# A change to a kernel

A Trainium2 kernel in raw Bass. Each change is traced through the code before it is run; then its result is given, and at the end why.

## The inputs

From the reference program:

~~~python
D_MODEL = 1024
BATCH = 1
SEQ = 256
DEPTH = 2
MIX_WIDTH = D_MODEL
GDN_HEADS = 4
GDN_HEAD_DIM = 128
GDN_WIDTH = GDN_HEADS * GDN_HEAD_DIM
GDN_CONV = 4
GDN_CHUNK = 64
NSA_HEADS = 8
NSA_KV_HEADS = 2
NSA_HEAD_DIM = 64
NSA_WIDTH = NSA_HEADS * NSA_HEAD_DIM
NSA_KV_WIDTH = NSA_KV_HEADS * NSA_HEAD_DIM
CMP_LEN = 32
CMP_STRIDE = 16
CMP_HIDDEN = 2 * NSA_HEAD_DIM
SEL_BLOCK = 64
N_SELECT = 16
WINDOW = 512
Q_BLOCK = 128
ROPE_THETA = 500000.0
ROT_DIM = NSA_HEAD_DIM // 4
D_FF = 2816
N_ADA = 9
NORM_EPS = 1e-6
IN_SIZES = (3 * GDN_WIDTH, GDN_WIDTH, GDN_HEADS, GDN_HEADS,
            NSA_WIDTH, NSA_KV_WIDTH, NSA_KV_WIDTH, NSA_KV_WIDTH,
            NSA_KV_WIDTH, NSA_KV_WIDTH, NSA_KV_WIDTH, 3 * NSA_HEADS)
IN_WIDTH = sum(IN_SIZES)
N_MIXERS = 2
N_META = 16
BLOCK = 128
EPS = 1e-6
NEG_INF = -1e30
FOX_HEADS = 16
FOX_HEAD_DIM = D_MODEL // FOX_HEADS
FOX_IN = 3 * D_MODEL + FOX_HEADS
FOX_FORGET_BIAS = 2.0
HG_HEADS = 8
HG_KEY_DIM = 128
N_GROUPS = 4
TOP_K = 2
def setup_inputs(seed=0):
    out = dict(first_inputs(seed))
    for name, value in second_inputs(seed + 1).items():
        if name != "x":
            out[name + "_2"] = value
    return out
def setup_inputs(seed=0):
    import zlib
    import numpy as np
    out = dict(_drawn_inputs(seed))
    spreads = {}
    factors = {'norm_g': 2.789,
     'gdn_norm_g': 5.031,
     'cmp_pe_k': 4.696,
     'nsa_norm_g': 4.081,
     'fox_norm_2': 3.613,
     'fox_b_f_2': 2.75,
     'fox_q_norm_2': 4.021,
     'fox_k_norm_2': 7.068,
     'hg_norm_2': 3.996,
     'hg_b_f_2': 64.0,
     'hg_lb_logits_2': 2.976,
     'hg_o_norm_2': 14.468,
     'moe_b_grp_2': 23.765,
     'moe_b_rt_2': 16.221,
     'moe_norm_2': 6.003}
    for name, (base, spread) in spreads.items():
        noise = np.random.default_rng([zlib.crc32(name.encode()), seed]).standard_normal(out[name].shape)
        drawn = base * np.exp(spread * noise) if base else spread * noise
        out[name] = jnp.asarray(drawn.astype(out[name].dtype))
    for name, factor in factors.items():
        out[name] = (out[name] * factor).astype(out[name].dtype)
    return out
~~~

## The kernel

This version passes the check below. Parts that the changes do not touch are left out, as marked.

~~~python
from contextlib import ExitStack
import numpy as np
import concourse.bass as bass
from concourse import mybir
P = 128
D = 1024
KC = D // P
T1 = 256
META = 16
T2 = T1 + META
DEPTH = 2
NADA = 9 * D // P
# ... lines 13 to 15 left out
NE = 32
W = 64
SLOTS = 2 * T2
GROUPS, PER_GROUP = 4, 8
# ... lines 20 to 24 left out
RING = 8
COLS = 256
SLAB = KC * COLS
NEG = -1e30
KT2 = ((0, META), (META, P), (META + P, P))
# ... lines 30 to 32 left out
HI_RING = 6
I32 = mybir.dt.int32
U32 = mybir.dt.uint32
ALU = mybir.AluOpType
ACT = mybir.ActivationFunctionType
X_AXIS = mybir.AxisListType.X
def layout(items):
    at, out = 0, {}
    for name, width in items:
        out[name] = (at, width)
        at += width
# ... lines 44 to 50 stand in the diff
                    ("moe_g", 2 * KC), ("a_log", DEPTH * GH), ("dt", DEPTH * GH), ("moe_b", DEPTH * 36),
                    ("fox_bf_row", FOXH), ("w2k", DEPTH * 64), ("w2v", DEPTH * 64), ("pek", DEPTH * 16),
                    ("pev", DEPTH * 16), ("wf", KC * FOXH), ("wr", DEPTH * KC * 36)])
# ... lines 54 to 60 left out
    for at, layer, first in (((0, 0), 0, ADA_PART), ((0, 1), 1, 0), ((1, 0), 1, ADA_PART)):
# ... lines 62 to 71 left out
    for st in stages:
# ... lines 73 to 139 left out
        for i, slab in ((1, 11), (2, 12)):
# ... lines 141 to 155 left out
    jobs, read, n = [], [], {"act": 0, "dve": 0}
    for st in stages:
# ... lines 158 to 166 left out
    for st in stages:
# ... lines 168 to 173 left out
        elif st[0] in ("mix", "fox", "hg"):
# ... lines 175 to 187 left out
    part = lambda w, i, at=0: rows(w[:, at + i * COLS:at + (i + 1) * COLS], KC)
# ... lines 189 to 239 left out
    return np.ascontiguousarray(np.concatenate([parts[n] for n in VEC], axis=1))
def const_pack():
# ... lines 242 to 255 left out
    out["levT"] = np.concatenate([m.T for m in lev], axis=1)
    out["cneg"] = np.concatenate([np.where(16 * np.arange(NCMP)[None] + 31 <= t0 + q, 0.0, NEG) for t0, _ in KT1], axis=1)
    d = r % 64
# ... lines 259 to 264 stand in the diff
    return np.ascontiguousarray(np.concatenate([np.asarray(out[n], np.float32) for n in CONST], axis=1))
# ... lines 266 to 283 left out
        assert key not in seen, key
# ... lines 285 to 287 left out
def build(nc, ap, stages, marks):
    plan = slab_plan(stages)
    free = releases(plan)
    with ExitStack() as ctx:
# ... lines 292 to 311 left out
        arena, arena_parts = twice("arena", [P, 21640])
        ps = ctx.enter_context(nc.psum_tensor("ps", [P, 8, 512], F32))
        col = lambda name, i=0, n=1: vec[:, VEC[name][0] + i:VEC[name][0] + i + n]
        cst = lambda name, i=0, n=P: const[:, CONST[name][0] + i:CONST[name][0] + i + n]
        ident, ones, upper = cst("ident"), cst("ones"), cst("upper")
        eps = cst("eps", 0, 1)
        def view(at, *shape, whole=arena):
            n = int(np.prod(shape))
            v = whole[:, at:at + n]
            if len(shape) == 1:
                return v
            names = "abcd"[:len(shape)]
            return v.rearrange(f"p ({' '.join(names)}) -> p {' '.join(names)}", **dict(zip(names, shape)))
        s = {n: sem(n) for n in (
            "consts", "x_in", "pos_in", "cond_ready", "table_ready", "act_chain", "dve_chain",
            "sq_ready", "ss_ready", "rstd_ready", "h_mul", "h_ready", "ada_rows", "ada_acc", "ada_chain", "ada_col", "w_hi", "w_lo",
            "h_hi", "h_lo",
            "up_done", "silu_done", "hid_done", "y_done", "y_added", "proj_done", "proj_act",
# ... lines 330 to 336 stand in the diff
            eng.wait_ge(slot_loaded[i % RING], 16 * (i // RING + 1))
# ... lines 338 to 363 left out
        def stepper(engine, l=None, path="sparse"):
            eng = {"pe": nc.tensor, "act": nc.scalar, "dve": nc.vector}[engine]
            name = (lambda e: e + "_step") if l is None else (lambda e: f"{path}_{e}{l}")
            def mark(ins, *key):
                marks.put(name(engine), key)
                ins.then_inc(s[name(engine)], 1)
            def await_(other, *key):
                eng.wait_ge(s[name(other)], marks.value(name(other), key))
            return mark, await_
        jobs, job_read = job_table(stages)
        written = x_written(stages)
        bank = lambda i, n=512: ps[:, i, 0:n]
        xs = lambda n: x[:, :, T2 - n:T2]
        QI, QO, ZS, NQK, VC, KC2, VT, SMALL = 0, 3108, 6180, 7204, 8996, 9252, 10276, 10788
        UU, PPP, LO = 0, 1024, 2048
        KCMP, HC, VCMP, CB = SMALL + 264, 11108, 11168, 11296
        VB, KBE, KD, DECT, LL, QE, TT, OT, NW, STATE, VN = (11300, 12324, 13348, 14372, 15396, 16420, 17444, 18468,
# ... lines 381 to 396 left out
        before = lambda q, e: sum(j[4] == e for j in jobs[:job_at[q]])
# ... lines 398 to 421 left out
        RT, GT, GTT, GSEL, GBC = 0, 480, 576, 848, 1392
# ... lines 423 to 428 stand in the diff
        def up_at(e, k, hh):
# ... lines 430 to 435 left out
        part = lambda at, *shape: view(at, *shape, whole=arena_parts)
# ... lines 437 to 471 left out
        def _(pe):
# ... lines 473 to 743 left out
            def hg_scan(q):
# ... lines 745 to 793 left out
                for c in range(HGH):
                    await_("act", q, "hosq", c // 4)
# ... lines 796 to 846 stand in the diff
                ysb, ge = view(YSB, 2, 512), view(GE, 2, T2)
                def up_part(e, k):
                    if k == 0:
                        await2("act", "xe", e)
                        if e >= 2:
                            await2("dve", "hte", e - 2)
# ... lines 853 to 867 left out
                def down_part(e):
                    await2("dve", "hide", e)
                    if e:
                        await2("act", "ysb", e - 1)
                    for hh in range(2):
                        slab_here(pe, slab + down_at(e, hh))
                        wt = slab_view(slab + down_at(e, hh), 2)
                        for j in range(2):
                            for dh in range(2):
                                mm = nc.tensor.matmul(ps[W * dh:W * dh + W, 3, :], hide[:, e % 2, j, W * hh:W * hh + W],
                                                      wt[:, j, 512 * dh:512 * dh + 512], start=(hh == 0 and j == 0),
# ... lines 879 to 884 stand in the diff
# ... lines 885 to 887 left out
                        for dh in range(2):
                            rows64 = slice(W * dh, W * dh + W)
# ... lines 890 to 915 stand in the diff
                def up(k):
                    ex, hh = divmod(k, 2)
# ... lines 918 to 935 left out
                def down(k):
# ... lines 937 to 941 left out
                    for d in range(KC):
# ... lines 943 to 947 left out
                        mm.then_inc(s[f"d_y{l}" if d < KC - 1 else "xd"], 1)
# ... lines 949 to 954 left out
                def step(k):
                    if k + 1 < steps:
                        if (k + 1) % 2 == 0:
# ... lines 958 to 965 stand in the diff
# ... lines 966 to 969 left out
                with pe.Fori(0, steps // 8 - 2) as it:
# ... lines 971 to 973 left out
# ... lines 974 to 982 stand in the diff
                    dense_pe(q, l, slab)
                with pe.Else():
                    sparse_pe(q, l, slab)
            summed = [0] * (len(stages) + 1)
            norms_before = [sum(r[0] != "ada" for r in stages[:q]) for q in range(len(stages) + 1)]
            def ss_pair(q, pair):
                n, nb = norm_of(stages[q])[0], norms_before[q]
                pe.wait_ge(s["sq_ready"], 4 * nb + pair + 1)
# ... lines 991 to 1058 left out
            for q, st in enumerate(stages):
# ... lines 1060 to 1130 left out
                elif st[0] == "hg":
# ... lines 1132 to 1135 left out
                    await_("dve", q, "y_hg")
# ... lines 1137 to 1144 stand in the diff
            chain = [0]
            trip = [None]
            def w(name, value, per_trip):
                act.wait_ge(s[name], value if trip[0] is None else trip[0] * per_trip + value)
# ... lines 1149 to 1152 left out
            def split_hi(i):
                m = split_at[i]
                slab_here(act, i)
                if m >= HI_RING:
                    name, value = free[split_slabs[m - HI_RING]]
# ... lines 1158 to 1256 left out
                def copy(n):
                    br, i, j = units[n]
                    _, _, vv, tiles, keys = attn_operands(st, br, i, j)
                    qn = tiles[i][1]
                    await_("pe", q, "turn", n)
                    if n >= 2:
                        await_("pe", q, "pv", n - 2)
                    for e in range(2):
                        c = 0
                        if vv[e][0][1] < P:
                            kn = vv[e][0][1]
                            ins = nc.scalar.copy(pt[0:kn, n % 2, e, 0:qn], ps[0:kn, 4 + e, 0:qn])
                            c = 1
                        if c < len(vv[e]):
                            m = len(vv[e])
                            ins = nc.scalar.copy(pt[:, n % 2, e, c * P:m * P], ps[:, 4 + e, c * P:m * P])
                    mark(ins, q, "pt", n)
# ... lines 1274 to 1332 left out
            def hg_act(q, job, st):
# ... lines 1334 to 1391 left out
                for c in range(KC):
                    await_("pe", q, "hon", c)
# ... lines 1394 to 1414 stand in the diff
                def gather(e):
                    at = act.value_load(expert_at(e), min_val=0, max_val=SLOTS)
                    if e >= 2:
                        act.wait_ge(s["xu"], 2 * NE * l + 2 * (e - 1))
                    mark2(nc.scalar.copy(view(XE, 2, KC, W)[:, e % 2], view(XS, KC, SLOTS + W)[:, :, bass.ds(at, W)]),
                          "xe", e)
                def silu_e(e):
                    act.wait_ge(s["xu"], 2 * NE * l + 2 * e + 2)
                    if e >= 2:
                        await2("dve", "hte", e - 2)
                    mark2(nc.scalar.activation(sile[:, e % 2], ps[:, e % 2, 0:STEP], ACT.Silu), "sile", e)
                def take_y(e):
                    act.wait_ge(s["xd"], 2 * NE * l + 2 * e + 2)
# ... lines 1428 to 1437 stand in the diff
                    if e + 1 < NE:
# ... lines 1439 to 1450 stand in the diff
                def gates(e):
                    w(f"gb_ps{l}", e + 1, 4)
                    nc.scalar.copy(view(GBC, 2, T2)[:, e % 2], bank(6, T2)).then_inc(s[f"gb_ready{l}"], 1)
                def step(k):
# ... lines 1455 to 1458 left out
                    for f in range(2):
# ... lines 1460 to 1466 left out
                        nc.scalar.activation(sil[:, f, 0:T2], bank(f, T2), ACT.Silu).then_inc(s[f"d_silu{l}"], 1)
                await2("pe", "gt")
# ... lines 1469 to 1476 left out
                for k in range(steps - 8, steps):
# ... lines 1478 to 1484 stand in the diff
                    dense_act(q, l)
                with act.Else():
                    sparse_act(q, l)
            def norm_root(q, n_norm, n):
                name, value = written[q]
                nc.scalar.preload_act_table_set("natural_log_exp_and_others")
                for i in range(4):
                    act.wait_ge(s[name], value if name in ("moe_x", "x_in") else value - 6 + 2 * i)
# ... lines 1493 to 1591 left out
        def _(dve):
# ... lines 1593 to 1728 left out
                        mark(nc.vector.tensor_tensor(lo[:, s4], dd[:, s4], m4, ALU.mult), q, "lo", lev, t)
# ... lines 1730 to 1837 left out
                        mark(nc.vector.tensor_tensor(rd, rd, gates, ALU.mult), q, "gden", n)
# ... lines 1839 to 1896 left out
            def hg_dve(q, job):
# ... lines 1898 to 1988 left out
                mark(nc.vector.scalar_tensor_tensor(out=ho, in0=ho, scalar=col("hg_og"), in1=sq[:], op0=ALU.mult,
# ... lines 1990 to 2042 stand in the diff
                ge, tmp, rows4 = view(GE, 2, T2), view(GTMP, 2, T2), view(ROWS, 4, T2)
                def hidden_e(e):
                    await2("act", "sile", e)
                    if e >= 2:
                        await2("pe", "turn", e - 2)
                    mark2(nc.vector.tensor_tensor(hte[:, e % 2], ps[:, e % 2, STEP:2 * STEP], sile[:, e % 2], ALU.mult),
                          "hte", e)
                def take_turn(e):
                    await2("pe", "turn", e)
# ... lines 2052 to 2054 left out
                def gate_rows(e):
# ... lines 2056 to 2058 left out
                        mark2(nc.vector.scalar_tensor_tensor(out=tmp[:, j], in0=rows4[:, j], scalar=cst("slot_id", e, 1),
                                                             in1=rows4[:, 2 + j], op0=ALU.is_equal, op1=ALU.mult),
                              "gtmp", e, j)
                    if e >= 2:
                        await2("pe", "add", e - 2, 3)
                    await2("dve", "gtmp", e, 1)
                    mark2(nc.vector.tensor_tensor(ge[:, e % 2], tmp[:, 0], tmp[:, 1], ALU.add), "ge", e)
                def add(e):
                    for i in range(4):
                        await2("pe", "add", e, i)
                        for dh in range(2):
                            d = 4 * dh + i
                            if e:
# ... lines 2072 to 2078 stand in the diff
                    gate_rows(e)
                    if e + 1 < NE:
                        hidden_e(e + 1)
# ... lines 2082 to 2149 stand in the diff
                    if e >= 2:
                        w(f"gb_ps{l}", e - 1, 4)
                    onehot = ident[0:NE, e:e + 1] if trip[0] is None else ident[0:NE, bass.ds(trip[0] * 4 + e, 1)]
# ... lines 2153 to 2166 left out
                def dense_add(k):
                    for d in range(KC):
# ... lines 2169 to 2174 left out
                        nc.vector.tensor_tensor(x[:, d], bank(4 + d % 2, T2), x[:, d], ALU.add).then_inc(s["moe_x"], 1)
                def step(k):
                    if k + 1 < steps:
                        if (k + 1) % 2 == 0 and (k + 1) // 2 + 1 < NE:
# ... lines 2179 to 2184 stand in the diff
                gated(0)
# ... lines 2186 to 2260 left out
                link(nc.vector.tensor_scalar(ang, ang, cst("invf", 0, 1), None, ALU.mult))
# ... lines 2262 to 2367 left out
~~~

## The check

Each version is built for the chip and then run in the instruction-level simulator with its race detector on. The run must end, and the outputs must be finite and agree with the reference within bounds. A version can fail by a data race, a semaphore race, a deadlock, NaN or inf, wrong values, a read of memory that it has not written, or a refusal by the build. The simulator fills memory that was never written with NaN and refuses most reads of bytes that still belong to an earlier tile.

## Change 1, to the kernel above

~~~diff
--- before.py
+++ after.py
@@ -44,7 +44,7 @@
     return out, at
 CONST, NCONST = layout([("ident", P), ("ones", P), ("upper", P), ("negrow", T2), ("strict", P), ("blk64", P),
                         ("rope", P), ("lev", LEVELS * P), ("levT", LEVELS * P), ("cneg", 2 * NCMP),
-                        ("invf", 1), ("eps", 1), ("iota", SLOTS), ("slot_id", NE), ("sel", 1)])
+                        ("invf", 1), ("eps", 1), ("iota", SLOTS), ("slot_id", NE), ("sel", 1), ("rev", PER_GROUP)])
 VEC, NVEC = layout([("c", KC), ("ada_b", DEPTH * NADA), ("norm_g", DEPTH * 3 * KC), ("final_g", KC),
                     ("conv", DEPTH * 4 * 12), ("gdn_g", DEPTH), ("nsa_g", DEPTH), ("fox_g", KC), ("qg", 1),
                     ("kg", 1), ("hg_g", KC), ("hg_bf", KC), ("hg_lb", 2 * KC), ("hg_og", 1),
@@ -259,6 +259,7 @@
     inv = np.power(np.float32(500000.0), -(d % 8).astype(np.float32) * np.float32(2.0 / ROT))
     out["invf"] = np.where(d < ROT, inv, 0.0)[:, None]
     out["eps"] = np.full((P, 1), 1e-6)
+    out["rev"] = np.broadcast_to(PER_GROUP - np.arange(PER_GROUP)[None], (P, PER_GROUP))
     out["sel"] = (r % 32 == 0)[:, None]
     out["iota"] = np.broadcast_to(np.arange(SLOTS)[None], (P, SLOTS))
     out["slot_id"] = r[:, None] % W + W * np.arange(NE)[None]
@@ -330,7 +331,7 @@
             "proj_dve", "ada_ps", "rope_ready", "out_done", "pe_step", "act_step", "dve_step",
             "xu", "xd", "moe_x",
             *(f"{n}{l}" for l in range(2) for n in ("gb_in", "gb_ps", "gb_ready", "gated", "d_up", "d_silu", "d_hid",
-                                                    "d_y", "dense_pe", "dense_act",
+                                                    "d_y", "dense_pe", "dense_act", "dense_dve",
                                                     "sparse_pe", "sparse_act", "sparse_dve")))}
         slot_loaded = [sem(f"slot{i}_loaded") for i in range(RING)]
         def slab_here(eng, i):
@@ -423,6 +424,11 @@
         MM, OH, POS, PRD, STARTS, CNT, INTS = 1936, 2032, 2224, 2320, 2512, 2544, 2580
         XE, PM, PRQ, ROWS, HTOK, XS, SILE, HTE, HIDE, YSB, GE, GTMP = (2620, 3644, 5276, 5470, 6560, 9632, 14496, 15008,
                                                                         15520, 16032, 17056, 17600)
+        HTLO = 18144
+        LG, SEL, GOH, GCAND, GEXP, EL, ECAND, EL2, TOP1, TOP2 = (RT, RT + 108, RT + 236, RT + 248, RT + 260, RT + 272,
+                                                                RT + 296, RT + 368, RT + 320, RT + 344)
+        GMAX, GIDX, EMAX1, EIDX1, EMAX2, EIDX2, GSUM, PAIR, GDEN = (RT + 204 + 3 * i for i in range(9))
+        POSQ, SLOT, SLQ, GATE = GBC, RT + 392, RT + 398, RT + 404
         most_at = view(INTS, NE + 1).bitcast(I32)[0:1, NE:NE + 1]
         def expert_at(e):
             return view(INTS, NE + 1).bitcast(I32)[0:1, e:e + 1]
@@ -796,51 +802,51 @@
                     if c >= 4:
                         await_("act", q, "hon0", c - 4)
                     mark(nc.tensor.matmul(bank(c % 4, T2), ones, sq[:, c, :], start=True, stop=True), q, "hon", c)
+            def token_rows(q, g):
+                half, t = divmod(g, 3)
+                at, size = KT2[t]
+                if g == 5:
+                    await_("dve", q, "lg")
+                for i in range(4):
+                    mm = nc.tensor.transpose(ps[0:size, g, i * P:(i + 1) * P], h[:, 4 * half + i, at:at + size], ident)
+                mark(mm, q, "htok", g)
             def sort_tokens(q, l):
                 m3 = view(MM, 3, NE)
-                for t, (at, size) in enumerate(KT2):
-                    await_("dve", q, "m", t)
-                for t, (at, size) in enumerate(KT2):
-                    for u in range(t + 1):
-                        un = KT2[u][1]
-                        tri = (upper if u == t else ones)[0:un, 0:size]
-                        mm = nc.tensor.matmul(ps[0:size, 4 + t, 0:NE], tri, m3[0:un, u], start=(u == 0), stop=(u == t))
-                    mark(mm, q, "rank", t)
+                await_("dve", q, "m")
                 for u in range(3):
                     un = KT2[u][1]
                     mm = nc.tensor.matmul(ps[:, 7, 0:NE], ones[0:un], m3[0:un, u], start=(u == 0), stop=(u == 2))
                 mark(mm, q, "count")
-                n = 0
+                for t in range(3):
+                    for u in range(t + 1):
+                        un = KT2[u][1]
+                        mm = nc.tensor.matmul(ps[:, 6, NE * t:NE * t + NE], (upper if u == t else ones)[0:un], m3[0:un, u],
+                                              start=(u == 0), stop=(u == t))
+                mark(mm, q, "rank")
+                for g in range(6):
+                    await_("act", q, "htok", g)
+            def gather(q, half, mark_at, wait_at, banks):
+                hi, lo, pm = part(HTOK, 3, D), part(HTLO, 3, D), part(PM, 3, SLOTS)
+                for t in range(3):
+                    wait_at("dve", q, "pm", half, t)
+                for k in range(KC):
+                    wait_at("dve", q, "lo", 2 + 3 * (k // 4))
+                    if k >= 4:
+                        wait_at("act", q, "xs", half, k - 4)
+                    for t, (at, size) in enumerate(KT2):
+                        for w, rows_of in enumerate((hi, lo)):
+                            mm = nc.tensor.matmul(bank(banks[k % 4], T2), rows_of[0:size, t, k * P:(k + 1) * P],
+                                                  pm[0:size, t, half * T2:(half + 1) * T2], start=(t == 0 and w == 0),
+                                                  stop=(t == 2 and w == 1))
+                    mark_at(mm, q, "xs", half, k)
+            def slot_rows(q):
+                await_("dve", q, "gates")
                 for t, (at, size) in enumerate(KT2):
-                    for b in range(2):
-                        if n >= 4:
-                            await_("act", q, "htok", n - 4)
-                        for i in range(4):
-                            mm = nc.tensor.transpose(ps[0:size, n % 4, i * P:(i + 1) * P], h[:, 4 * b + i, at:at + size],
-                                                     ident)
-                        mark(mm, q, "htok", n)
-                        n += 1
-                htok, pm = view(HTOK, 3, D), view(PM, 3, SLOTS)
-                for i in range(6):
-                    await_("act", q, "htok", i)
-                await_("dve", q, "slots", 2)
-                for t, (at, size) in enumerate(KT2):
-                    for v, c in enumerate((152, 153, 108, 109)):
-                        value = view(RT + 160 * t, 160)[0:size, c:c + 1].to_broadcast([size, P])
+                    for v, c in enumerate((SLQ, SLQ + 1, GATE, GATE + 1)):
+                        value = view(c + 2 * t, 1)[0:size].to_broadcast([size, P])
                         mm = nc.tensor.matmul(ps[:, 4 + v, at:at + size], value, ident[0:size, 0:size],
                                               start=True, stop=True)
-                mark(mm, q, "rows")
-                for t in range(3):
-                    await_("dve", q, "pm", t)
-                for k in range(KC):
-                    for b in range(2):
-                        n = 2 * k + b
-                        if n >= 4:
-                            await_("act", q, "xs", n - 4)
-                        for t, (at, size) in enumerate(KT2):
-                            mm = nc.tensor.matmul(bank(n % 4, T2), htok[0:size, t, k * P:(k + 1) * P],
-                                                  pm[0:size, t, b * T2:(b + 1) * T2], start=(t == 0), stop=(t == 2))
-                        mark(mm, q, "xs", n)
+                return mm
             def sparse_pe(q, l, slab):
                 mark2, await2 = stepper("pe", l)
                 xe, hte, hide = view(XE, 2, KC, W), view(HTE, 2, 2 * P), view(HIDE, 2, 2, P)
@@ -879,6 +885,9 @@
                                                       stop=(hh == 1 and j == 1))
                         mm.then_inc(s["xd"], 1)
                 def combine(e):
+                    if e == 0:
+                        for k in range(4, KC):
+                            await2("act", q, "xs", 1, k)
                     await2("act", "ysb", e)
                     await2("dve", "ge", e)
                     for i in range(4):
@@ -890,26 +899,37 @@
                             mm = nc.tensor.matmul(ps[:, 4 + 2 * (i % 2) + dh, 0:T2], ysb[rows64, e % 2, i * P:(i + 1) * P],
                                                   ge[rows64, e % 2], start=True, stop=True)
                         mark2(mm, "add", e, i)
-                await_("dve", q, "rows")
                 up_part(0, 0)
                 up_part(0, 1)
+                mark2(slot_rows(q), "rows")
                 for e in range(NE):
                     if e + 1 < NE:
                         up_part(e + 1, 0)
                     turn(e)
+                    if e == 0:
+                        await2("dve", "rows")
+                        gather(q, 1, mark2, lambda engine, *key: (await2 if engine == "act" else await_)(engine, *key),
+                               (4, 5, 6, 7))
                     if e + 1 < NE:
                         up_part(e + 1, 1)
                     down_part(e)
                     if e:
                         combine(e - 1)
                 combine(NE - 1)
-            def route(q, l):
+            def route(q, l, h_at):
                 wr = col("wr", l * KC * 36, KC * 36).rearrange("p (k n) -> p k n", k=KC)
-                for t, (at, size) in enumerate(KT2):
-                    for k in range(KC):
-                        mm = nc.tensor.matmul(ps[0:size, 4 + t, 0:36], h[:, k, at:at + size],
-                                              wr[:, k], start=(k == 0), stop=(k == KC - 1))
-                    mark(mm, q, "logits", t)
+                for k in range(KC):
+                    pe.wait_ge(s["h_mul"], h_at + k + 1)
+                    mm = nc.tensor.matmul(ps[0:36, 4, 0:T2], wr[:, k], h[:, k, 0:T2], start=(k == 0), stop=(k == KC - 1))
+                mark(mm, q, "lgt")
+                token_rows(q, 0)
+                await_("act", q, "lgt")
+                for t, at in enumerate((0, META, META + P)):
+                    mm = nc.tensor.transpose(ps[:, 5, 36 * t:36 * t + 36], view(GSEL, T2)[0:36, at:at + P],
+                                             ident[0:36, 0:36])
+                mark(mm, q, "lg")
+                for g in range(1, 6):
+                    token_rows(q, g)
             def dense_pe(q, l, slab):
                 steps = 2 * NE
                 mark2, await2 = stepper("pe", l, "dense")
@@ -958,8 +978,9 @@
                             spread_gates((k + 1) // 2)
                         up(k + 1)
                     down(k)
-                await_("act", q, "xs", 2 * KC - 1)
-                await_("dve", q, "rows")
+                for k in range(4, KC):
+                    await_("act", q, "xs", 0, k)
+                await2("dve", "gt")
                 for t, (at, size) in enumerate(KT2):
                     mm = nc.tensor.transpose(ps[0:NE, 7, at:at + size], view(GT, 3, NE)[0:size, t], ident[0:size, 0:size])
                 mark2(mm, "gt")
@@ -974,9 +995,10 @@
                     trip[0] = None
                 for k in range(steps - 8, steps):
                     step(k)
-            def moe_pe(q, l, slab):
-                route(q, l)
+            def moe_pe(q, l, slab, h_at):
+                route(q, l, h_at)
                 sort_tokens(q, l)
+                gather(q, 0, mark, await_, (6, 7, 0, 1))
                 await_("dve", q, "ints")
                 most = pe.value_load(most_at, min_val=0, max_val=T2)
                 with pe.If(most > W):
@@ -1137,8 +1159,7 @@
                     run_jobs(q, st, 36, 44, slab, job, behind=True)
                     slab += 20
                 elif st[0] == "moe":
-                    pe.wait_ge(s["h_mul"], n_mul)
-                    moe_pe(q, st[1], slab)
+                    moe_pe(q, st[1], slab, n_mul - KC)
                     slab += 6 * NE
         @block.scalar
         def _(act):
@@ -1394,21 +1415,13 @@
                     mark(nc.scalar.activation(sq[:, c], bank(c % 4, T2), ACT.Ln, scale=1.0 / P, bias=eps), q, "hon0", c)
                 await_("act", q, "hon0", KC - 1)
                 mark(nc.scalar.activation(sq[:], sq[:], ACT.Exp, scale=-0.5), q, "hon")
-            def sort_tokens(q, l):
-                htok, xs = view(HTOK, 3, D), view(XS, KC, SLOTS + W)
-                n = 0
-                for t, (at, size) in enumerate(KT2):
-                    for b in range(2):
-                        await_("pe", q, "htok", n)
-                        mark(nc.scalar.copy(htok[0:size, t, 4 * b * P:4 * (b + 1) * P], ps[0:size, n % 4, :]), q, "htok", n)
-                        n += 1
+            def take_sorted(q, half, mark_at, wait_at, banks):
+                xs = view(XS, KC, SLOTS + W)
                 for k in range(KC):
-                    for b in range(2):
-                        n = 2 * k + b
-                        await_("pe", q, "xs", n)
-                        if n == 0:
-                            await_("dve", q, "xpad")
-                        mark(nc.scalar.copy(xs[:, k, b * T2:(b + 1) * T2], bank(n % 4, T2)), q, "xs", n)
+                    wait_at("pe", q, "xs", half, k)
+                    if half == 1 and k == 0:
+                        await_("dve", q, "xpad")
+                    mark_at(nc.scalar.copy(xs[:, k, half * T2:(half + 1) * T2], bank(banks[k % 4], T2)), q, "xs", half, k)
             def sparse_act(q, l):
                 mark2, await2 = stepper("act", l)
                 sile, ysb = view(SILE, 2, 2 * P), view(YSB, 2, 512)
@@ -1428,10 +1441,12 @@
                     if e >= 2:
                         await2("pe", "add", e - 2, 3)
                     mark2(nc.scalar.copy(ysb[:, e % 2], ps[:, 3, :]), "ysb", e)
-                await_("act", q, "xs", 2 * KC - 1)
+                await_("act", q, "xs", 0, KC - 1)
                 gather(0)
                 gather(1)
                 silu_e(0)
+                take_sorted(q, 1, mark2, await2, (4, 5, 6, 7))
+                await2("act", q, "xs", 1, KC - 1)
                 for e in range(NE):
                     if e + 2 < NE:
                         gather(e + 2)
@@ -1439,12 +1454,18 @@
                         silu_e(e + 1)
                     take_y(e)
             def route(q, l):
-                for t in (0, 1, 2):
+                await_("pe", q, "lgt")
+                mark(nc.scalar.copy(view(GSEL, T2)[0:36], ps[0:36, 4, 0:T2]), q, "lgt")
+                hi = part(HTOK, 3, D)
+                for g in range(6):
+                    half, t = divmod(g, 3)
                     size = KT2[t][1]
-                    r = view(RT + 160 * t, 160)[0:size]
-                    await_("dve", q, "top", t)
-                    nc.scalar.activation(r[:, 64:68], r[:, 36:40], ACT.Exp, bias=r[:, 60:61], accum_out=r[:, 61:62])
-                    mark(nc.scalar.activation(r[:, 62:63], r[:, 89:90], ACT.Exp, bias=r[:, 63:64]), q, "pair", t)
+                    await_("pe", q, "htok", g)
+                    mark(nc.scalar.copy(hi[0:size, t, 4 * half * P:4 * (half + 1) * P], ps[0:size, g, :]), q, "htok", g)
+                await_("dve", q, "gx")
+                mark(nc.scalar.activation(view(GEXP, 12), view(GEXP, 12), ACT.Exp), q, "gexp")
+                await_("dve", q, "pair")
+                mark(nc.scalar.activation(view(PAIR, 3), view(PAIR, 3), ACT.Exp), q, "pair")
             def dense_act(q, l):
                 steps = 2 * NE
                 mark2, await2 = stepper("act", l, "dense")
@@ -1478,7 +1499,7 @@
                     step(k)
             def moe_act(q, l):
                 route(q, l)
-                sort_tokens(q, l)
+                take_sorted(q, 0, mark, await_, (6, 7, 0, 1))
                 await_("dve", q, "ints")
                 most = act.value_load(most_at, min_val=0, max_val=T2)
                 with act.If(most > W):
@@ -1990,53 +2011,70 @@
                                                     op1=ALU.mult), q, "hon")
                 await_("dve", q, "hon")
                 mark(nc.vector.tensor_tensor(h[:], ho, hgt, ALU.mult), q, "y_hg")
+            def low_rows(q, g):
+                half, t = divmod(g, 3)
+                size = KT2[t][1]
+                await_("act", q, "htok", g)
+                cut = slice(4 * half * P, 4 * (half + 1) * P)
+                mark(nc.vector.tensor_tensor(part(HTLO, 3, D)[0:size, t, cut], ps[0:size, g, :],
+                                             view(HTOK, 3, D)[0:size, t, cut], ALU.subtract), q, "lo", g)
+            def place(q, half):
+                io = cst("iota", half * T2, T2)
+                for t, (at, size) in enumerate(KT2):
+                    slot = view(SLOT, 3, 2)[0:size, t]
+                    pm = part(PM, 3, SLOTS)[0:size, t, half * T2:(half + 1) * T2]
+                    mark(nc.vector.tensor_scalar(pm, io[0:size], slot[:, 0:1], None, ALU.is_equal), q, "p2", half, t)
+                    await_("dve", q, "p2", half, t)
+                    mark(nc.vector.scalar_tensor_tensor(out=pm, in0=io[0:size], scalar=slot[:, 1:2],
+                                                        in1=view(PM, 3, SLOTS)[0:size, t, half * T2:(half + 1) * T2],
+                                                        op0=ALU.is_equal, op1=ALU.add), q, "pm", half, t)
             def sort_tokens(q, l):
                 m3, oh = view(MM, 3, NE), view(OH, 3, 2, NE)
-                starts, cnt = view(STARTS, NE), view(CNT, NE)
-                slot_iota = cst("iota", 0, SLOTS)
+                starts, cnt, rank = view(STARTS, NE), ps[:, 7, 0:NE], ps[:, 6, 0:3 * NE].rearrange("p (t n) -> p t n", t=3)
+                pos, posq = view(POS, 3, NE), view(POSQ, 3, NE)
+                pr, prq = view(PRD, 3, 2, NE), view(PRQ, 3, 2, NE)
+                over3 = lambda v: v.rearrange("p (a n) -> p a n", a=1).to_broadcast([P, 3, NE])
+                over2 = lambda v: v.rearrange("p t (a n) -> p t a n", a=1).to_broadcast([P, 3, 2, NE])
+                for g in range(3):
+                    low_rows(q, g)
                 await_("pe", q, "count")
-                mark(nc.vector.tensor_copy(cnt, ps[:, 7, 0:NE]), q, "cnt")
-                await_("dve", q, "cnt")
                 mark(nc.vector.tensor_tensor_scan(starts, ones[:, 0:NE], cnt, 0.0, ALU.mult, ALU.add), q, "ends")
+                mark(nc.vector.tensor_reduce(view(CNT + NE, 1), cnt, X_AXIS, ALU.max), q, "most")
                 await_("dve", q, "ends")
                 mark(nc.vector.tensor_tensor(starts, starts, cnt, ALU.subtract), q, "starts")
-                mark(nc.vector.tensor_reduce(view(CNT + NE, 1), cnt, X_AXIS, ALU.max), q, "most")
-                await_("dve", q, "most")
+                await_("pe", q, "rank")
+                mark(nc.vector.tensor_tensor(pos, rank, m3, ALU.subtract), q, "pos")
                 ints = view(INTS, NE + 1).bitcast(I32)
-                nc.vector.tensor_copy(ints[:, 0:NE], starts)
-                mark(nc.vector.tensor_copy(ints[:, NE:NE + 1], view(CNT + NE, 1)), q, "ints")
-                for t, (at, size) in enumerate(KT2):
-                    r = view(RT + 160 * t, 160)[0:size]
-                    pos, pr = view(POS, 3, NE)[0:size, t], view(PRD, 3, 2, NE)[0:size, t]
-                    prq = view(PRQ, 3, 2, NE)[0:size, t]
-                    both = lambda v: v.rearrange("p (a n) -> p a n", a=1).to_broadcast([size, 2, NE])
-                    await_("pe", q, "rank", t)
-                    mark(nc.vector.tensor_tensor(pos, ps[0:size, 4 + t, 0:NE], m3[0:size, t], ALU.subtract), q, "pos", t)
-                    await_("dve", q, "pos", t)
-                    mark(nc.vector.scalar_tensor_tensor(out=prq[:, 0], in0=cst("iota", 0, NE)[0:size], scalar=float(W),
-                                                        in1=pos, op0=ALU.mult, op1=ALU.add), q, "posq", t)
-                    mark(nc.vector.tensor_tensor(pos, pos, starts[0:size], ALU.add), q, "pos2", t)
-                    await_("dve", q, "posq", t)
-                    mark(nc.vector.tensor_tensor(prq[:, 1], oh[0:size, t, 1], prq[:, 0], ALU.mult), q, "prq1", t)
-                    await_("dve", q, "prq1", t)
-                    mark(nc.vector.tensor_tensor(prq[:, 0], oh[0:size, t, 0], prq[:, 0], ALU.mult), q, "prq", t)
-                    await_("dve", q, "pos2", t)
-                    mark(nc.vector.tensor_tensor(pr, oh[0:size, t], both(pos), ALU.mult), q, "prd", t)
-                    await_("dve", q, "prd", t)
-                    mark(nc.vector.tensor_reduce(r[:, 150:152], pr, X_AXIS, ALU.add), q, "slot", t)
-                    mark(nc.vector.tensor_reduce(r[:, 152:154], prq, X_AXIS, ALU.add), q, "slots", t)
-                for t, (at, size) in enumerate(KT2):
-                    r = view(RT + 160 * t, 160)[0:size]
-                    await_("dve", q, "slots", t)
-                    pm = view(PM, 3, SLOTS)[0:size, t]
-                    io = slot_iota[0:size]
-                    mark(nc.vector.tensor_scalar(pm, io, r[:, 150:151], None, ALU.is_equal), q, "p2", t)
-                    await_("dve", q, "p2", t)
-                    mark(nc.vector.scalar_tensor_tensor(out=pm, in0=io, scalar=r[:, 151:152], in1=pm, op0=ALU.is_equal,
-                                                        op1=ALU.add), q, "pm", t)
+                nc.vector.tensor_copy(ints[:, NE:NE + 1], view(CNT + NE, 1))
+                await_("dve", q, "pos")
+                mark(nc.vector.scalar_tensor_tensor(out=posq, in0=over3(cst("iota", 0, NE)), scalar=float(W), in1=pos,
+                                                    op0=ALU.mult, op1=ALU.add), q, "posq")
+                mark(nc.vector.tensor_tensor(pos, pos, over3(starts), ALU.add), q, "pos2")
+                mark(nc.vector.tensor_copy(ints[:, 0:NE], starts), q, "ints")
+                await_("dve", q, "pos2")
+                mark(nc.vector.tensor_tensor(pr, oh, over2(pos), ALU.mult), q, "prd")
+                mark(nc.vector.tensor_tensor(prq, oh, over2(posq), ALU.mult), q, "prq")
+                await_("dve", q, "prd")
+                mark(nc.vector.tensor_reduce(view(SLOT, 3, 2), pr, X_AXIS, ALU.add), q, "slot")
+                await_("dve", q, "prq")
+                mark(nc.vector.tensor_reduce(view(SLQ, 3, 2), prq, X_AXIS, ALU.add), q, "slots")
+                await_("dve", q, "slot")
+                place(q, 0)
+                for g in range(3, 6):
+                    low_rows(q, g)
+                pair, gate = view(PAIR, 3), view(GATE, 3, 2)
+                await_("act", q, "gexp")
+                mark(nc.vector.tensor_reduce(view(GSUM, 3), view(GEXP, 3, 4), X_AXIS, ALU.add), q, "gsum")
+                await_("act", q, "pair")
+                await_("dve", q, "gsum")
+                mark(nc.vector.scalar_tensor_tensor(out=view(GDEN, 3), in0=pair, scalar=1.0, in1=view(GSUM, 3),
+                                                    op0=ALU.add, op1=ALU.mult), q, "gden")
+                await_("dve", q, "gden")
+                mark(nc.vector.reciprocal(gate[:, :, 0], view(GDEN, 3)), q, "gate1")
+                await_("dve", q, "gate1")
+                mark(nc.vector.tensor_tensor(gate[:, :, 1], gate[:, :, 0], pair, ALU.mult), q, "gates")
+                place(q, 1)
                 mark(nc.vector.memset(view(XS, KC, SLOTS + W)[:, :, SLOTS:], 0.0), q, "xpad")
-                await_("pe", q, "rows")
-                mark(nc.vector.tensor_copy(view(ROWS, 4, T2), ps[:, 4:8, 0:T2]), q, "rows")
             def sparse_dve(q, l):
                 mark2, await2 = stepper("dve", l)
                 sile, hte, hide = view(SILE, 2, 2 * P), view(HTE, 2, 2 * P), view(HIDE, 2, 2 * P)
@@ -2072,7 +2110,9 @@
                                 dve.wait_ge(s["moe_x"], MOE_ADDS * l + 2 * (8 * (e - 1) + 2 * i + dh + 1))
                             nc.vector.tensor_tensor(x[:, d], ps[:, 4 + 2 * (i % 2) + dh, 0:T2], x[:, d], ALU.add)\
                                 .then_inc(s["moe_x"], 2)
-                await_("dve", q, "rows")
+                await2("pe", "rows")
+                mark2(nc.vector.tensor_copy(view(ROWS, 4, T2), ps[:, 4:8, 0:T2]), "rows")
+                await2("dve", "rows")
                 hidden_e(0)
                 for e in range(NE):
                     take_turn(e)
@@ -2082,68 +2122,52 @@
                     if e:
                         add(e - 1)
                 add(NE - 1)
+            def first_of(q, name, values, top, cand, index, onehot, n):
+                wide = lambda v: v.rearrange("p (t a) -> p t a", a=1).to_broadcast([P, 3, n])
+                rev = cst("rev", PER_GROUP - n, n).rearrange("p (a n) -> p a n", a=1).to_broadcast([P, 3, n])
+                mark(nc.vector.tensor_reduce(top, values, X_AXIS, ALU.max), q, name + "max")
+                await_("dve", q, name + "max")
+                mark(nc.vector.tensor_tensor(cand, values, wide(top), ALU.is_equal), q, name + "eq")
+                await_("dve", q, name + "eq")
+                mark(nc.vector.tensor_tensor(cand, cand, rev, ALU.mult), q, name + "cand")
+                await_("dve", q, name + "cand")
+                mark(nc.vector.tensor_reduce(index, cand, X_AXIS, ALU.max), q, name + "idx")
+                await_("dve", q, name + "idx")
+                mark(nc.vector.tensor_tensor(onehot, rev, wide(index), ALU.is_equal), q, name + "oh")
             def route(q, l):
-                for t, (at, size) in enumerate(KT2):
-                    r = view(RT + 160 * t, 160)[0:size]
-                    await_("pe", q, "logits", t)
-                    mark(nc.vector.tensor_tensor(r[:, 0:36], ps[0:size, 4 + t, 0:36],
-                                                 col("moe_b", 36 * l, 36)[0:size], ALU.add), q, "lg", t)
-                    mark(nc.vector.memset(r[:, 40:44], NEG), q, "lpad", t)
-                    await_("dve", q, "lpad", t)
-                    mark(nc.vector.tensor_copy(r[:, 36:40], r[:, 0:4]), q, "lgrp", t)
-                    await_("dve", q, "lgrp", t)
-                    mark(nc.vector.max(r[:, 44:52], r[:, 36:44]), q, "gmax", t)
-                    await_("dve", q, "gmax", t)
-                    mark(nc.vector.max_index(r[:, 96:104].bitcast(U32), r[:, 44:52], r[:, 36:44]), q, "gidx", t)
-                    mark(nc.vector.tensor_scalar(r[:, 60:61], r[:, 44:45], -1.0, None, ALU.mult), q, "gneg", t)
-                    await_("dve", q, "gidx", t)
-                    mark(nc.vector.tensor_copy(r[:, 104:105], r[:, 96:97].bitcast(U32)), q, "gf", t)
-                    await_("dve", q, "gf", t)
-                    mark(nc.vector.tensor_scalar(r[:, 52:56], cst("iota", 0, 4)[0:size], r[:, 104:105], None,
-                                                 ALU.is_equal), q, "goh", t)
-                    await_("dve", q, "goh", t)
-                    oh = r[:, 52:56].rearrange("p (g e) -> p g e", e=1).to_broadcast([size, GROUPS, PER_GROUP])
-                    mark(nc.vector.tensor_tensor(r[:, 112:144].rearrange("p (g e) -> p g e", g=GROUPS),
-                                                 r[:, 4:36].rearrange("p (g e) -> p g e", g=GROUPS), oh, ALU.mult),
-                         q, "esel", t)
-                    await_("dve", q, "esel", t)
-                    mark(nc.vector.tensor_reduce(r[:, 80:88], r[:, 112:144].rearrange("p (g e) -> p e g", g=GROUPS),
-                                                 X_AXIS, ALU.add), q, "el", t)
-                    await_("dve", q, "el", t)
-                    mark(nc.vector.max(r[:, 88:96], r[:, 80:88]), q, "emax", t)
-                    await_("dve", q, "emax", t)
-                    mark(nc.vector.max_index(r[:, 96:104].bitcast(U32), r[:, 88:96], r[:, 80:88]), q, "eidx", t)
-                    mark(nc.vector.tensor_scalar(r[:, 63:64], r[:, 88:89], -1.0, None, ALU.mult), q, "eneg", t)
-                    await_("dve", q, "eidx", t)
-                    mark(nc.vector.tensor_copy(r[:, 106:108], r[:, 96:98].bitcast(U32)), q, "ef", t)
-                    await_("dve", q, "ef", t)
-                    mark(nc.vector.scalar_tensor_tensor(out=r[:, 106:108], in0=r[:, 104:105].to_broadcast([size, 2]),
-                                                        scalar=float(PER_GROUP), in1=r[:, 106:108], op0=ALU.mult,
-                                                        op1=ALU.add), q, "top", t)
-                for t, (at, size) in enumerate(KT2):
-                    r = view(RT + 160 * t, 160)[0:size]
-                    oh, io = view(OH, 3, 2, NE)[0:size, t], cst("iota", 0, NE)[0:size]
-                    await_("dve", q, "top", t)
-                    for j in range(2):
-                        mark(nc.vector.tensor_scalar(oh[:, j], io, r[:, 106 + j:107 + j], None, ALU.is_equal),
-                             q, "oh", t, j)
-                    await_("dve", q, "oh", t, 1)
-                    mark(nc.vector.tensor_tensor(view(MM, 3, NE)[0:size, t], oh[:, 0], oh[:, 1], ALU.add), q, "m", t)
-                for t, (at, size) in enumerate(KT2):
-                    r = view(RT + 160 * t, 160)[0:size]
-                    await_("act", q, "pair", t)
-                    mark(nc.vector.scalar_tensor_tensor(out=r[:, 108:109], in0=r[:, 62:63], scalar=1.0, in1=r[:, 61:62],
-                                                        op0=ALU.add, op1=ALU.mult), q, "wd", t)
-                    await_("dve", q, "wd", t)
-                    mark(nc.vector.reciprocal(r[:, 108:109], r[:, 108:109]), q, "w1", t)
-                    await_("dve", q, "w1", t)
-                    mark(nc.vector.tensor_tensor(r[:, 109:110], r[:, 108:109], r[:, 62:63], ALU.mult), q, "w2", t)
-                    await_("dve", q, "w2", t)
-                    g, oh = view(GT, 3, NE)[0:size, t], view(OH, 3, 2, NE)[0:size, t]
-                    mark(nc.vector.tensor_scalar(g, oh[:, 0], r[:, 108:109], None, ALU.mult), q, "g1", t)
-                    await_("dve", q, "g1", t)
-                    mark(nc.vector.scalar_tensor_tensor(out=g, in0=oh[:, 1], scalar=r[:, 109:110], in1=g, op0=ALU.mult,
-                                                        op1=ALU.add), q, "gates", t)
+                lg, goh, el = view(LG, 3, 36), view(GOH, 3, GROUPS), view(EL, 3, PER_GROUP)
+                top1, top2, el2 = view(TOP1, 3, PER_GROUP), view(TOP2, 3, PER_GROUP), view(EL2, 3, PER_GROUP)
+                bias = col("moe_b", 36 * l, 36).rearrange("p (a n) -> p a n", a=1).to_broadcast([P, 3, 36])
+                await_("pe", q, "lg")
+                mark(nc.vector.tensor_tensor(lg, ps[:, 5, 0:108].rearrange("p (t n) -> p t n", t=3), bias, ALU.add), q, "lg")
+                await_("dve", q, "lg")
+                first_of(q, "g", lg[:, :, 0:GROUPS], view(GMAX, 3), view(GCAND, 3, GROUPS), view(GIDX, 3), goh, GROUPS)
+                gmax = view(GMAX, 3).rearrange("p (t a) -> p t a", a=1).to_broadcast([P, 3, GROUPS])
+                mark(nc.vector.tensor_tensor(view(GEXP, 3, GROUPS), lg[:, :, 0:GROUPS], gmax, ALU.subtract), q, "gx")
+                await_("dve", q, "goh")
+                sel = view(SEL, 3, GROUPS, PER_GROUP)
+                each = goh.rearrange("p t (g e) -> p t g e", e=1).to_broadcast([P, 3, GROUPS, PER_GROUP])
+                mark(nc.vector.tensor_tensor(sel, lg[:, :, GROUPS:36].rearrange("p t (g e) -> p t g e", g=GROUPS), each,
+                                             ALU.mult), q, "esel")
+                await_("dve", q, "esel")
+                mark(nc.vector.tensor_reduce(el, sel.rearrange("p t g e -> p t e g"), X_AXIS, ALU.add), q, "el")
+                await_("dve", q, "el")
+                first_of(q, "e1", el, view(EMAX1, 3), view(ECAND, 3, PER_GROUP), view(EIDX1, 3), top1, PER_GROUP)
+                await_("dve", q, "e1oh")
+                mark(nc.vector.scalar_tensor_tensor(out=el2, in0=top1, scalar=NEG, in1=el, op0=ALU.mult, op1=ALU.add),
+                     q, "el2")
+                await_("dve", q, "el2")
+                first_of(q, "e2", el2, view(EMAX2, 3), view(ECAND, 3, PER_GROUP), view(EIDX2, 3), top2, PER_GROUP)
+                mark(nc.vector.tensor_tensor(view(PAIR, 3), view(EMAX2, 3), view(EMAX1, 3), ALU.subtract), q, "pair")
+                oh = view(OH, 3, 2, NE)
+                for j, top in enumerate((top1, top2)):
+                    if j:
+                        await_("dve", q, "e2oh")
+                    among = top.rearrange("p t (g e) -> p t g e", g=1).to_broadcast([P, 3, GROUPS, PER_GROUP])
+                    mark(nc.vector.tensor_tensor(oh[:, :, j].rearrange("p t (g e) -> p t g e", g=GROUPS), each, among,
+                                                 ALU.mult), q, "oh", j)
+                await_("dve", q, "oh", 1)
+                mark(nc.vector.tensor_tensor(view(MM, 3, NE), oh[:, :, 0], oh[:, :, 1], ALU.add), q, "m")
             def dense_dve(q, l):
                 steps = 2 * NE
                 def select_gates(e):
@@ -2179,6 +2203,14 @@
                             select_gates((k + 1) // 2 + 1)
                         gated(k + 1)
                     dense_add(k)
+                mark2, await2 = stepper("dve", l, "dense")
+                gate, oh = view(GATE, 3, 2), view(OH, 3, 2, NE)
+                each = gate.rearrange("p t (j e) -> p t j e", e=1).to_broadcast([P, 3, 2, NE])
+                await_("dve", q, "gates")
+                mark2(nc.vector.tensor_tensor(view(PRD, 3, 2, NE), oh, each, ALU.mult), "og")
+                await2("dve", "og")
+                mark2(nc.vector.tensor_tensor(view(GT, 3, NE), view(PRD, 3, 2, NE)[:, :, 0], view(PRD, 3, 2, NE)[:, :, 1],
+                                              ALU.add), "gt")
                 dve.wait_ge(s[f"dense_act{l}"], 1)
                 select_gates(0)
                 select_gates(1)
~~~

### Trace

1. Hunks in order.
 - CONST gains `rev` (8 columns). The semaphores gain `dense_dve{l}`. New arena offsets appear: HTLO, LG and others.
 - PE: `token_rows` (banks 0-5), a new `sort_tokens` (rank in bank 6, count in bank 7), `gather` by halves, and `slot_rows` (banks 4-7). `combine`, `sparse_pe`, `route`, `dense_pe` and `moe_pe` change, the last taking `h_at`.
 - ACT: `take_sorted`, a new `route`, and calls in `sparse_act` and `moe_act`.
 - DVE: `low_rows`, `place`, batched `sort_tokens`, `first_of`, batched `route`. The ROWS copy moves into `sparse_dve`, and the GT computation into `dense_dve`.

2. Do the new arena offsets overlap? LG is 0-108, SEL 108-204, and the nine 3-column items 204-231. GOH is 236-248, GCAND 248-260, GEXP 260-272, EL 272-296 and ECAND 296-320. TOP1 is 320-344, TOP2 344-368, EL2 368-392, SLOT 392-398, SLQ 398-404 and GATE 404-410. RT ends at 480. HTLO is 18144 + 3072 = 21216, under 21640. POSQ takes 96 columns of GBC. No overlap.

3. Are rows 16-127 of tile t=0 written? The logits transpose takes `view(GSEL, T2)[0:36, at:at + P]` with at = 0, 16, 144, so each tile fills 128 rows and the last ends at 272. LG, OH, MM and POS are whole. The rank matmul uses `(upper if u == t else ones)[0:un]` with all 128 output columns, so bank 6 is whole too. The duplicate rows are cut by `m3[0:un, u]` and `[0:size]`. No unwritten read.

4. Rank has three groups in bank 6, each with its own `start`. Group t finishes before t+1 begins, and clearing written-bits does not clear data, as the Trainium skill's PSUM page says. The sums survive.

5. PE route: `pe.wait_ge(s["h_mul"], h_at + k + 1)` for k=0..7 reaches n_mul at k=7, before `token_rows(q, 0)`. That increments arrive one per chunk in chunk order stands in left-out lines. Bank 4 (lgt) is rewritten at g=4 after `await_("act", q, "lgt")`. Bank 5 (lg) is rewritten at g=5 after `await_("dve", q, "lg")`. DVE reads bank g only after `await_("act", q, "htok", g)`, so the two readers do not collide.

6. Gather of half 0 uses banks 6, 7, 0, 1. The `pm` wait follows DVE's reads of count and rank. Banks 0 and 1 at k=2,3 come after `lo` 2 and after htok 0-5. At k=4, `lo` 5 and ACT xs 0 are waited. `up_part(0, 0)` then waits for `xe` 0, which ACT issues after its own `xs, 0, 7`. `slot_rows` writes banks 4-7, whose readers (among them lo 4 and 5, and xs 0, 1, 4 and 5) are already past. The half-1 gather waits for DVE `rows`, the copy out of those banks. `combine(0)` waits for xs 1, k=4..7. These closures hold line by line.

7. Can `gather(0)` and `gather(1)` on ACT read XS half 1 before it exists? On the sparse path most ≤ 64, so starts[1] ≤ 64 and the reads end by column 128, below 272. `gather(2)` comes after `await2("act", q, "xs", 1, KC - 1)`. In bounds and written.

8. Deadlock? PE issues up 0, rows, up_part(1,0), turn(0). DVE waits for PE `rows`, copies, then hidden_e(0) waits for `sile` 0. ACT issues gather 0, gather 1 and silu 0 before it waits for the half-1 xs. On route, ACT lgt → PE lg → DVE lg → PE g=5 → ACT htok 5 → gexp is acyclic. On the dense path, DVE `gt` → PE `gt` → ACT → `dense_act` is also acyclic. No cycle in the printed lines.

9. Removed waits in DVE `sort_tokens`. The old block had `await_("dve", q, "most")` before `tensor_copy(ints[:, NE:NE + 1], view(CNT + NE, 1))`. The new order is: scan (mark `ends`), reduce into CNT+NE (mark `most`), `await_("dve", q, "ends")`, subtract (`starts`), `await_("pe", q, "rank")`, subtract (`pos`), then the unmarked `nc.vector.tensor_copy(ints[:, NE:NE + 1], view(CNT + NE, 1))`, and only then `await_("dve", q, "pos")`.
 If `ends` has dve_step value v, `most` is v+1, `starts` v+2 and `pos` v+3. The largest self-wait before the copy is v, one short of `most`.

10. Does another wait imply v+1? PE's rank needs only DVE `m`, which is earlier than `ends`. ACT's `htok` waits, in `low_rows`, came earlier too. So nothing orders the reduce's write of column 2576 with the copy's read. The Vector page of the Trainium skill says the drain between DVE ops is not a data fence and that a same-engine read-after-write needs a semaphore. It also reports that one intervening op removed the stale read on silicon. Two ops stand between here, so real values may come out right, but that is not a semaphore edge, and a race detector built on waits would see none.

11. Is it the only such gap? `starts` (v+2) is read by pos2 after the `pos` wait (v+3). Posq is covered when prq is formed, since `pos2` comes after it. GMAX is waited inside `first_of` before `gx`, and EMAX1/EMAX2 before `pair`. `each` is used after `goh`, `top1` after `e1oh`, `top2` after `e2oh`. PM's second write waits for `p2`, and GSUM, GDEN and gate1 are each waited. In `dense_dve`, `og` follows `gates` and `gt` follows `og`. Every other producer is awaited, so step 9 is the exception.

12. Values and legality: rev for n=4 is 4,3,2,1, giving the first maximum. NEG times the one-hot removes top1. hi plus lo restores the token rows. DVE instructions that read PSUM have one PSUM tensor input. Nothing wrong appears.

13. Weighing: the copy of `most` into INTS has no wait on its producer, on every schedule, on both layers. The doubt is only whether the detector accepts two intervening DVE ops as order; the page's stated rule says a semaphore is needed. A reported race on CNT+NE is the expected first failure.

Verdict before the run: it fails with a data race (chance of passing: 31 in 100).

### Result

The version read memory that it had not written, or went out of bounds.

~~~text
RuntimeError: Attempt to read data for sbuf tensor arena (id: 21) accessed memory that's potentially conflicting with
  - arena_parts (line 293, 
~~~

## Trying a fix

The message refuses a read made through `arena` (id: 21) over bytes that conflict with `arena_parts` (line 293); it is cut after that. `part` addresses `arena_parts` and `view` addresses `arena`, likely two names for the same bytes. ACT `route` writes HTOK through `hi = part(HTOK, 3, D)`, but `low_rows`, added by the change, subtracts `view(HTOK, 3, D)`, so its first call reads bytes held by the other name. `place` repeats the slip: `pm` is written through `part(PM, 3, SLOTS)` and read back as `view(PM, 3, SLOTS)`. A repair has to read both through the name that wrote them. Moving the writers to `view` would only shift the mismatch to the matmuls in `gather`. Apart from this, step 9's missing wait on `most` stands and is supplied by waiting for `most`, which follows `ends`.

~~~diff
--- before.py
+++ after.py
@@ -2018,5 +2018,5 @@
                 cut = slice(4 * half * P, 4 * (half + 1) * P)
                 mark(nc.vector.tensor_tensor(part(HTLO, 3, D)[0:size, t, cut], ps[0:size, g, :],
-                                             view(HTOK, 3, D)[0:size, t, cut], ALU.subtract), q, "lo", g)
+                                             part(HTOK, 3, D)[0:size, t, cut], ALU.subtract), q, "lo", g)
             def place(q, half):
                 io = cst("iota", half * T2, T2)
@@ -2027,6 +2027,5 @@
                     await_("dve", q, "p2", half, t)
                     mark(nc.vector.scalar_tensor_tensor(out=pm, in0=io[0:size], scalar=slot[:, 1:2],
-                                                        in1=view(PM, 3, SLOTS)[0:size, t, half * T2:(half + 1) * T2],
-                                                        op0=ALU.is_equal, op1=ALU.add), q, "pm", half, t)
+                                                        in1=pm, op0=ALU.is_equal, op1=ALU.add), q, "pm", half, t)
             def sort_tokens(q, l):
                 m3, oh = view(MM, 3, NE), view(OH, 3, 2, NE)
@@ -2041,5 +2040,5 @@
                 mark(nc.vector.tensor_tensor_scan(starts, ones[:, 0:NE], cnt, 0.0, ALU.mult, ALU.add), q, "ends")
                 mark(nc.vector.tensor_reduce(view(CNT + NE, 1), cnt, X_AXIS, ALU.max), q, "most")
-                await_("dve", q, "ends")
+                await_("dve", q, "most")
                 mark(nc.vector.tensor_tensor(starts, starts, cnt, ALU.subtract), q, "starts")
                 await_("pe", q, "rank")
~~~

HTOK and PM are then written and read only through `part`, so neither read crosses names, and PE already reads both that way. The wait for `most` covers `ends` and adds no cycle, as both marks precede it on DVE. The main risk is the left-out definition of `twice`: if the second name has another element type, the build may refuse it as a Vector input. A fault in the later halves could also have been hidden. A pass is more likely than not. Chance of passing: 72 in 100.

The patched version passed the check.

The pass confirms that HTOK and PM read through `part` satisfy the check. The first two hunks change the name and add no order. For the reported fault they likely just quiet the check, since the program would read the same bytes as before; that rests on `twice`, which is left out. The third hunk is separate: the wait for `most` adds the order that step 9 found missing, but no run tested it alone. The patched version was not run on a chip. All of the change is kept, and the printed code shows no further place to mend.

## Why change 1 failed

The rule comes from the check: bytes last written through one name of the arena may, for most reads, not be read through the other, even with the wait in place. The printed part of the message names no instruction; the `low_rows` read for g=0 is the likely one, because it precedes `place(q, 0)` on DVE. The two reads are ordered by `htok` and `p2`, so a chip would likely have read the same values (not run). Before the change, `sort_tokens` used `view` throughout.

The trace in hindsight. No step traced the name by which HTOK and PM are reached. Step 5 followed the `htok` wait into `low_rows` only for banks, and step 11 passed PM with "PM's second write waits for `p2`". Both took offset and order as enough. The printed `part = lambda at, *shape: view(at, *shape, whole=arena_parts)` was there to be set beside each reader. Step 12's "Nothing wrong appears" falls with it.

Steps 9 and 10 found a real gap. The run stopped without reporting it, and `low_rows` comes earlier on DVE, so whether the detector objects is not known. Step 13 wrongly ranked it as the first failure. The patched version does not have the gap: its wait for `most` stands before the subtract that makes `starts`, and so before the copy. On silicon, the Vector page reports that one intervening op removed the stale read in its measured case, so harm there is not shown.

To carry over. When a change moves a buffer's writes to a second tensor laid over the same memory, check every reader of those offsets for the same tensor name, in-place rereads included, as well as for its wait.
